# A change to a kernel

A Trainium2 kernel in raw Bass. Each change is traced through the code before it is run; then its result is given, and at the end why.

## The inputs

From the reference program:

~~~python
D_MODEL = 1024
BATCH = 1
SEQ = 256
DEPTH = 2
GRID_W = 64
CTX_LEN = 256
N_MIXERS = 3
CHUNK = 64
EPS = 1e-6
ALPHA = (2 * DEPTH) ** 0.25
BETA = (8 * DEPTH) ** -0.25
M_INNER = 2 * D_MODEL
M_HEADS = 4
M_DV = M_INNER // M_HEADS
M_DQK = M_DV // 2
M_CONV = 3
A_HEADS = 8
A_QLORA = 384
A_KVLORA = 256
A_DNOPE = 128
A_DROPE = 64
A_DV = 128
ROPE_BASE = 10000.0
Q_BLOCK = 128
G_HEADS = 4
G_DK = D_MODEL // (2 * G_HEADS)
G_DV = D_MODEL // G_HEADS
G_RANK = 16
G_TAU = 16.0
FFN_DIM = 2816
FFN_CONV = 3
D_MIX = D_MODEL
N_MIXERS_2 = 4
GROUP_W = D_MIX // N_MIXERS_2
N_PARTS = 10
D_IN = N_PARTS * GROUP_W
CONV_A_K = 31
DIFF_HEADS = 4
DIFF_DQK = GROUP_W // (2 * DIFF_HEADS)
DIFF_DV = 2 * DIFF_DQK
ROPE_HALF = DIFF_DQK // 2
CHUNK_2 = 128
SG_GROUPS = 4
SG_DIM = GROUP_W // SG_GROUPS
CONV_D_K = 3
D_FF = 4 * D_MODEL
_drawn_inputs = setup_inputs
def setup_inputs(seed=0):
    out = dict(first_inputs(seed))
    for name, value in second_inputs(seed + 1).items():
        if name != "x":
            out[name + "_2"] = value
    return out
def setup_inputs(seed=0):
    import zlib
    import numpy as np
    out = dict(_drawn_inputs(seed))
    spreads = {}
    factors = {'ada_b': 3.916,
     'ffn_conv_b': 8.0,
     'm_conv_b': 6.625,
     'm_norm_g': 8.0,
     'a_w_dq': 8.0,
     'a_q_norm': 8.0,
     'a_w_uq': 8.0,
     'a_w_dkv': 4.399,
     'a_kv_norm': 8.0,
     'a_w_ukv': 3.143,
     'a_w_out': 4.073,
     'conv_a_b_2': 8.0,
     'ln_a_g_2': 7.239,
     'ln_a_b_2': 64.0,
     'lam_q1_2': 3.938,
     'lam_k1_2': 5.672,
     'lam_q2_2': 8.0,
     'lam_k2_2': 8.0,
     'subln_g_2': 7.194,
     'sg_ln_g_2': 7.737,
     'sg_ln_b_2': 64.0,
     'sg_b_2': 7.562,
     'norm2_g_2': 3.477}
    for name, (base, spread) in spreads.items():
        noise = np.random.default_rng([zlib.crc32(name.encode()), seed]).standard_normal(out[name].shape)
        drawn = base * np.exp(spread * noise) if base else spread * noise
        out[name] = jnp.asarray(drawn.astype(out[name].dtype))
    for name, factor in factors.items():
        out[name] = (out[name] * factor).astype(out[name].dtype)
    return out
~~~

## The kernel

This version passes the check below. Parts that the changes do not touch are left out, as marked.

~~~python
import math
from contextlib import ExitStack
import numpy as np
import concourse.bass as bass
from concourse import mybir
F32 = mybir.dt.float32
F32R = mybir.dt.float32r
ALU = mybir.AluOpType
ACT = mybir.ActivationFunctionType
AX_X = mybir.AxisListType.X
P = 128
D = 1024
DT = D // P
CTX = 256
T = 512
LAT = slice(CTX, T)
# ... lines 17 to 19 left out
FFN_T = 22
MLA_H = 8
RING = 4
BANKS = 4
UNIT = 1024
LINE = 512
OFF_LINE = 16
LEAD = 2
CONV_TAPS = 11
ADA_LAYER = 6 * D // P
ADA0 = 2 * D // P
ADA_RING = 2
MLA_SCALE = 192 ** -0.5
DIFF_SCALE = 32 ** -0.5
# ... lines 34 to 40 stand in the diff
def rng(full):
    return slice(0, T) if full else LAT
def span(*starts, width=P):
    return np.concatenate([np.arange(s, s + width) for s in starts])
class Linear:
    def __init__(self, name, source, k_tiles, groups, full=True, token_major=False, freed_by="act", row0=0,
                 kc=None, order=None):
# ... lines 48 to 50 left out
        self.kc = kc or UNIT // self.width
# ... lines 52 to 72 left out
    both = [(k, j) for i in range(19) for k, j in ((i, 1), (12 + i, 0))]
# ... lines 74 to 83 left out
        for half in range(2):
# ... lines 85 to 111 left out
        for half in range(2):
# ... lines 113 to 141 left out
LIN, PHASES, UNITS, TILES, ADA_MACS = plan()
hid0 = {"f0": 0, "f1": 22, "g0": 44, "g1": 76}
def ada_conds(f):
    layer, m = divmod(f, ADA_LAYER)
# ... lines 146 to 176 left out
def two_stacks(nc, A):
    with ExitStack() as ctx:
        def sb(name, shape, dt=F32, stack=ctx, line=32):
            return stack.enter_context(nc.sbuf_tensor(name, shape, dt, align_bytes=line))
        sems = {}
        def sem(name):
            if name not in sems:
                sems[name] = ctx.enter_context(nc.semaphore(name))
            return sems[name]
        mod_dot = sb("mod_dot", [P, 2, 48, 2])
        ones = sb("ones", [P, P])
        ident = sb("ident", [P, P])
        vec1 = sb("vec1", [P, NV1])
        cond = sb("cond", [P, 2, 8, 2])
        mod = sb("mod", [P, 2, 48, 2])
        small = sb("small", [P, 64])
        eps = sb("eps", [P, 1])
        raw = sb("raw", [P, RING, UNIT], line=LINE)
        w_hi = sb("w_hi", [P, RING, UNIT], F32R)
        w_lo = sb("w_lo", [P, RING, UNIT], F32R)
        ada_ring = sb("ada_ring", [P, ADA_RING, D])
        ada_junk = sb("ada_junk", [P, D])
        crow = sb("crow", [P, 2, D])
# ... lines 200 to 202 left out
        xv = sb("xv", [P, 16 * T])
        X = xv[:, 0:8 * T].rearrange("p (t n) -> p t n", n=T)
        TMP = xv[:, 8 * T:16 * T].rearrange("p (t n) -> p t n", n=T)
        V = xv[:, :].rearrange("p (s e) -> p s e", e=4 * T)
        MEAN, RSTD = TMP[:, 6], TMP[:, 7]
        with ExitStack() as st:
            m_hi = sb("m_hi", [P, 16, T], F32R, st, LINE)
            with ExitStack() as inner:
                qk = sb("qk", [P, 16, T], F32, inner)
            hs = sb("hs", [P, 16, T], F32R, st)
            wgt = sb("wgt", [P, 8 * T], F32, st)
            rows = sb("rows", [P, T], F32, st)
            with ExitStack() as inner:
# ... lines 216 to 222 stand in the diff
        mneg = wgt[:, 3840:3872].rearrange("p (d b h) -> p d b h", d=2, b=4)
        floor = wgt[:, 3872:3904].rearrange("p (d b h) -> p d b h", d=2, b=4)
        den = wgt[:, 3904:3912].rearrange("p (d b) -> p d b", d=2)
        inv = wgt[:, 3912:3920].rearrange("p (d b) -> p d b", d=2)
        hsq = wgt[:, 3920:3924]
        hrs = wgt[:, 3924:3928]
        def hs_hi(i):
            return hs[:, hs_tile(i), :]
        def gated(h, b):
            if h % 2 == 0:
                return og[:, 12 + b, :]
# ... lines 234 to 245 left out
        with ExitStack() as st:
            vec2 = sb("vec2", [P, NV2], F32, st)
            h_hi = sb("h_hi", [P, 8, T], F32R, st, LINE)
            h_lo = sb("h_lo", [P, 8, T], F32R, st)
# ... lines 250 to 252 left out
            with ExitStack() as inner:
# ... lines 254 to 263 left out
                vm = sb("vm", [P, 4, D], F32, inner)
# ... lines 265 to 278 left out
        PS = ctx.enter_context(nc.psum_tensor("PS", [P, 8, T], F32))
# ... lines 280 to 285 left out
        def columns_at(tensor, i, full, cols=slice(0, T)):
            return tensor[:, i, cols] if full else packed(tensor, i)
        def SQ(n):
            return TMP[:, 4 + n % 2]
        def out_bank(h):
            return 7 if h == MLA_H - 1 else 2 + h % 2
        def turned_probs(h):
# ... lines 293 to 305 stand in the diff
                    sp.wait_ge(sem("w_split"), u - RING + 1)
                n = A["units_width"][u]
                sp.dma_start(raw[:, w_slot(u), 0:n], A["weights"][u, :, 0:n]).then_inc(sem(f"raw_in{w_slot(u)}"), 16)
                if u == 0:
                    for i in range(2):
                        sp.dma_start(MT[:, 4 * i:4 * i + 4, :], A["x0"][:, 4 * i:4 * i + 4, :]).then_inc(sem(f"x0_in{i}"), 16)
                while ada_out < len(ADA_MACS) and (ada_out < ADA_RING or ADA_MACS[ada_out - ADA_RING][0] + RING - 1 <= u):
                    if ada_out >= ADA_RING:
                        sp.wait_ge(sem("ada_mac"), ada_steps(ada_out - ADA_RING + 1))
                    slot = ada_out % ADA_RING
                    sp.dma_start(ada_ring[:, slot, :], A["ada"][ada_out]).then_inc(sem(f"ada_in{slot}"), 16)
                    ada_out += 1
            sp.wait_ge(sem("out_done"), 16)
        @block.gpsimd
        def _(pool):
            pool.wait_ge(sem("h_lo"), 8)
            for i, half in enumerate((h0_hi, h0_lo)):
                pool.dma_start(A["h0_spill"][:, 8 * i:8 * i + 8, :], half[:]).then_inc(sem("h0_out"), 16)
            pool.wait_ge(sem("up_c"), 16)
            pool.dma_start(gate_w[:], A["gate_w"]).then_inc(sem("gate_w_in"), 16)
            pool.wait_ge(sem("h0_out"), 32)
            last = LIN["qk"].u0 + 28
            for c in range(4):
                _, _, _, what, value = UNITS[last + c]
                pool.wait_ge(sem(what), value)
                pool.dma_start(m_hi[:, 4 * c:4 * c + 4, :], A["h0_spill"][:, 4 * c:4 * c + 4, :]).then_inc(sem(f"h0_in{c}"), 16)
            for h in range(NH):
                for i in range(8):
                    d, b = divmod(i, 4)
                    pool.wait_ge(sem("expw"), 8 * h + i + 1)
                    lo, hi = w_span(b)
                    if (d, b) == (1, 1):
                        ap, at = WD[:, d, lo + P:hi], 0
                    else:
                        ap, at = WD[:, d, hi - CTX:hi], (b % 2) * P
# ... lines 341 to 345 left out
            pool.dma_start(X[:, :, :], A["x0"]).then_inc(sem("x_in"), 16)
            pool.wait_ge(sem("ada_mac"), ada_steps(BLOCK_MACS))
            pool.dma_start(crow[:].rearrange("p v k -> p (v k)"), A["crow"][1:2, :].broadcast_to([P, 2 * D])).then_inc(sem("crow_in1"), 16)
            pool.wait_ge(sem("tile_done"), LIN["dkv"].t0)
            pool.dma_start(vec2[:], A["vec2"]).then_inc(sem("vec2_in"), 16)
            pool.dma_start(arope[:], A["arope"]).then_inc(sem("arope_in"), 16)
            pool.dma_start(arot[:], A["arot"]).then_inc(sem("arope_in"), 16)
            pool.wait_ge(sem("h_lo"), 8 * 3)
            pool.dma_start(X[:, :, 0:CTX], A["ctx2"]).then_inc(sem("ctx2_in"), 16)
            for l in range(2):
                pool.wait_ge(sem("tile_done"), LIN["zg1" if l else "kv0"].t0)
                for name, dst, src in (("drope", drope, A["drope"]), ("drot", drot, A["drot"]), ("sgw", sgw, A["sgw"][l])):
                    pool.dma_start(dst[:], src).then_inc(sem("mix_in"), 16)
                for g in range(4):
                    pool.dma_start(sgb[64 * (g % 2):64 * (g % 2) + 64, g // 2, :],
                                   A["sgb"][l, g:g + 1, :].broadcast_to([64, P])).then_inc(sem("mix_in"), 16)
            pool.wait_ge(sem("final"), 8)
            pool.dma_start(A["out"], X[:, :, LAT]).then_inc(sem("out_done"), 16)
        @block.tensor
# ... lines 365 to 385 stand in the diff
                    pe.wait_ge(sem(what), value)
                r = rng(ph.full)
                for g in range(FRONT.get(name, 0), len(ph.groups)):
                    for c, ks in enumerate(ph.chunks):
                        u = ph.u0 + g * ph.nch + c
                        s = w_slot(u)
                        pe.wait_ge(sem("w_split"), u + 1)
                        for m in range(ph.tpg):
                            t = ph.t0 + g * ph.tpg + m
                            if c == 0 and t >= BANKS:
                                freed, n = TILES[t - BANKS]
                                pe.wait_ge(sem(f"free_{freed}"), n)
                            for kk, k in enumerate(ks):
                                if each and g == 0 and m == 0:
                                    pe.wait_ge(sem(each[0]), each[1] + k + 1)
                                if ph.token_major:
                                    at = slice(kk * ph.width, (kk + 1) * ph.width)
                                    pairs = [(hi(k)[:, m * P:(m + 1) * P], w_hi[:, s, at]),
                                             (hi(k)[:, m * P:(m + 1) * P], w_lo[:, s, at]),
                                             (lo(k)[:, m * P:(m + 1) * P], w_hi[:, s, at])]
                                    out = PS[:, t % BANKS, 0:ph.width]
                                else:
                                    at = slice(kk * ph.width + m * P, kk * ph.width + (m + 1) * P)
                                    pairs = [(w_hi[:, s, at], hi(k)), (w_hi[:, s, at], lo(k)), (w_lo[:, s, at], hi(k))]
                                    out = PS[:, t % BANKS, r]
                                for i, (a, b) in enumerate(pairs):
                                    mm = pe.matmul(out, a, b, start=(k == 0 and i == 0),
                                                   stop=(k == ph.k_tiles - 1 and i == 2))
                            if c == ph.nch - 1:
                                mm.then_inc(sem("tile_done"), 1)
                            elif m == ph.tpg - 1:
                                mm.then_inc(sem("unit_used"), 1)
                        if between:
                            between(g, c)
                    if behind:
                        behind(g)
            def front(names, hi, lo, each):
                r = rng(LIN[names[0]].full)
                parts = [(LIN[name], g, m) for name in names for g in range(FRONT[name]) for m in range(LIN[name].tpg)]
                def products(ph, g, m, k):
                    t, c = ph.t0 + g * ph.tpg + m, k // ph.kc
                    u = ph.u0 + g * ph.nch + c
                    if m == 0 and k % ph.kc == 0:
                        pe.wait_ge(sem("w_split"), u + 1)
                    if k == 0 and t >= BANKS:
                        freed, n = TILES[t - BANKS]
                        pe.wait_ge(sem(f"free_{freed}"), n)
                    at = k % ph.kc * ph.width + m * P
                    w = (w_hi[:, w_slot(u), at:at + P], w_lo[:, w_slot(u), at:at + P])
                    for i, (a, b) in enumerate(((w[0], hi(k)), (w[0], lo(k)), (w[1], hi(k)))):
                        mm = pe.matmul(PS[:, t % BANKS, r], a, b, start=(k == 0 and i == 0), stop=(k == 7 and i == 2))
                    if k == 7:
                        mm.then_inc(sem("tile_done"), 1)
                    elif m == ph.tpg - 1 and k % ph.kc == ph.kc - 1:
                        mm.then_inc(sem("unit_used"), 1)
                for k in range(OUTER):
                    pe.wait_ge(sem(each[0]), each[1] + k + 1)
                    for ph, g, m in parts:
                        products(ph, g, m, k)
                for ph, g, m in parts:
                    for k in range(OUTER, 8):
                        if (ph, g, m) == parts[0]:
                            pe.wait_ge(sem(each[0]), each[1] + k + 1)
                        products(ph, g, m, k)
# ... lines 450 to 459 left out
            def keep_busy(n, bank=7):
                for _ in range(n):
                    pe.matmul(PS[:, bank, LAT][:, 0:P], ones[:], ones[:], start=True, stop=True)
            def residual_product(name, hi, lo, full, mean, **more):
                r = rng(full)
                if mean:
                    n, width = nln[0], T if full else CTX
                    def first_sum(g):
                        if g == 1:
                            pe.wait_ge(sem("tiles_added"), nacc[0] + 1)
                            pe.matmul(PS[:, 4, r], ones[:], MEAN[:, r], start=True, stop=True).then_inc(sem("shift_sum"), 1)
                    linear(name, hi, lo, behind=first_sum, **more)
# ... lines 472 to 475 left out
                    pe.matmul(PS[:, 4, r], ones[:], MEAN[:, r], start=True, stop=False)
# ... lines 477 to 479 left out
                    pe.matmul(PS[:, 5, r], ones[:], RSTD[:, r], start=True, stop=False)
                    pe.wait_ge(sem("free_dve"), LIN[name].free0 + 8)
                    pe.matmul(PS[:, 4, r], ones[:], X[:, 7, r], start=False, stop=True).then_inc(sem("xsum"), 1)
                    pe.wait_ge(sem("sq_made"), nsq[0])
                    pe.matmul(PS[:, 5, r], ones[:], SQ(nsq[0] - 1)[:, 0:width], start=False, stop=True).then_inc(sem("sq_used"), 1)
                else:
                    linear(name, hi, lo, **more)
# ... lines 487 to 490 left out
                    pe.matmul(PS[:, 5, r], ones[:], RSTD[:, r], start=True, stop=True).then_inc(sem("xsum"), 1)
                if name != "g1out1":
                    keep_busy(({True: 14, False: 8} if mean else {True: 14, False: 7})[full])
            pe.wait_ge(sem("cond"), 1)
            first_modulation()
            h0 = (lambda k: h0_hi[:, k, :], lambda k: h0_lo[:, k, :])
            mx = (lambda k: m_hi[:, k, :], lambda k: m_lo[:, k, :])
            heads = (hs_hi, lambda k: m_lo[:, k, :])
# ... lines 499 to 505 stand in the diff
                for k in range(16):
                    w = slice(k * 16, (k + 1) * 16)
                    for i, (a, b) in enumerate(((gate_hi, m_hi), (gate_hi, m_lo), (gate_lo, m_hi))):
                        mm = pe.matmul(PS[0:16, 4, :], a[:, w], b[:, k, :], start=(k == 0 and i == 0), stop=(k == 15 and i == 2))
                mm.then_inc(sem("gate_mm"), 1)
            def gate_rows():
                pe.wait_ge(sem("gate_all"), 1)
                for q in range(4):
                    at = 8 * (q % 2) + 4 * (q // 2)
                    pe.matmul(PS[0:4, 4 + q, :], ident[0:16, at:at + 4], gate_all[:], start=True, stop=True)\
                        .then_inc(sem("gate_rows"), 1)
            def gate_columns():
                pe.wait_ge(sem("gate_m"), 1)
                pe.wait_ge(sem("gate_pre"), 4)
                for i in range(4):
                    for b in range(4):
                        at = 16 * i + 4 * b
                        mm = pe.transpose(PS[:, 4, at:at + 4], gates[:, 2 + i, b * P:(b + 1) * P], ident[0:4, 0:4])
# ... lines 524 to 531 left out
            keep_busy(18)
            linear("qk", *mx, each=("xc_lo", 0), behind=behind_qk)
            def gate_tile(h, b):
                ph, n = LIN["og"], 4 * h + b
# ... lines 536 to 564 left out
            def turn_weights(h):
                for b in range(4):
# ... lines 567 to 570 left out
                    lo, _ = w_span(b)
# ... lines 572 to 596 left out
            pe.wait_ge(sem("free_act"), LIN["qk"].free0 + 16)
# ... lines 598 to 683 left out
            for l in range(2):
# ... lines 685 to 727 left out
                def keys_and_values():
                    pe.wait_ge(sem("free_act"), zp.free0)
                    pe.wait_ge(sem("lam_prod"), l + 1)
                    pe.matmul(PS[:, 6, 0:2], ones[0:32, :], small[0:32, 48:50], start=True, stop=True).then_inc(sem("lam_mm"), 1)
# ... lines 732 to 869 left out
        def _(act):
            nsplit, nsq, nsd, chain = [0], [0], [0], [0]
            def split_to(n):
                while nsplit[0] < min(n, len(UNITS)):
                    u = nsplit[0]
                    s, w = w_slot(u), A["units_width"][u]
                    act.wait_ge(sem(f"raw_in{s}"), 16 * (u // RING + 1))
                    if u >= RING:
                        act.wait_ge(sem(UNITS[u - RING][3]), UNITS[u - RING][4])
                    act.activation(w_hi[:, s, 0:w], raw[:, s, 0:w], ACT.Copy).then_inc(sem("w_hi"), 1)
                    nsplit[0] += 1
# ... lines 881 to 888 left out
            def square(ap, width, bias=0.0):
                if nsq[0] >= 2:
                    act.wait_ge(sem("sq_used"), nsq[0] - 1)
                act.activation(SQ(nsq[0])[:, 0:width], ap, ACT.Square, bias=bias).then_inc(sem("sq_made"), 1)
                nsq[0] += 1
            def root(ap, bank, cols, count, xsum=None):
                if xsum:
                    act.wait_ge(sem("xsum"), xsum)
                else:
                    act.wait_ge(sem("sq_used"), nsq_after[nsd[0]])
                nsd[0] += 1
# ... lines 900 to 921 stand in the diff
                act.wait_ge(sem(f"crow_in{blk}"), 16)
                act.activation(crow[:].rearrange("p v k -> p (v k)"), crow[:].rearrange("p v k -> p (v k)"),
                               ACT.Silu).then_inc(sem("crow"), 1)
                act.preload_act_table_set(LN_EXP)
            def silu_xc(i):
                act.wait_ge(sem("free_dve"), LIN["up"].free0 + i + 1)
                act.activation(qk[:, i, :], MT[:, i % 4, :], ACT.Silu).then_inc(sem("up_c"), 1)
            def up(i, t):
# ... lines 930 to 933 left out
            phase("up", up)
# ... lines 935 to 945 left out
            ph = LIN["qk"]
            for i in range(16):
                act.activation(m_hi[:, i, :], qk[:, i, :], ACT.Copy).then_inc(sem("xc_hi"), 1)
                if i % 4 == 3:
                    split_to(ph.u0 + LEAD + i // 4 + 1)
            def q_or_k(i, t):
# ... lines 952 to 954 left out
                act.activation(qk[:, i, :], PS[:, t % BANKS, :], ACT.Copy, scale=1.0 if i < 8 else 1.0 / 16)\
                    .then_inc(sem("free_act"), 1)
                if i == 5:
# ... lines 958 to 960 left out
                    act.activation(gates[:, 4:6, :], gates[:, 4:6, :], ACT.Ln, bias=1.0).then_inc(sem("gate_ln"), 1)
# ... lines 962 to 965 left out
                if i == 13:
                    act.wait_ge(sem("gcol_t"), 1)
                    act.activation(wgt[:, 3872:3904], PS[:, 4, 32:64], ACT.Exp, scale=-1.0).then_inc(sem("floor"), 1)
            phase("qk", q_or_k)
            def sigmoid(h, b):
# ... lines 971 to 975 left out
                act.wait_ge(sem("tile_done"), LIN["og"].t0 + n + 1)
                act.activation(gated(h, b), PS[:, 6 + n % 2, :], ACT.Sigmoid).then_inc(sem("free_act"), 1)
            def decays(h):
                for i in range(8):
                    d, b = divmod(i, 4)
                    lo, hi = w_span(b)
# ... lines 982 to 997 left out
            def head_norm(h):
                act.wait_ge(sem("hrs"), h + 1)
                for b in range(4):
                    act.activation(gated(h, b), gated(h, b), ACT.Identity, scale=hrs[:, b:b + 1]).then_inc(sem("hs_norm"), 1)
            def head_hi(h, banks):
                for e in range(4):
# ... lines 1004 to 1006 left out
                    act.activation(hs_hi(i), PS[:, banks[e], :], ACT.Identity, scale=vec1[:, g:g + 1]).then_inc(sem("hs_hi"), 1)
            og = LIN["og"]
            for h in range(NH):
# ... lines 1010 to 1017 left out
                for b in range(4):
                    lo, hi = w_span(b)
                    act.activation(WD[:, 0, lo:hi], WD[:, 0, lo:hi], ACT.Identity, scale=inv[:, 0, b:b + 1]).then_inc(sem("wscale"), 1)
# ... lines 1021 to 1034 left out
            def centred(name, full, n, following=None):
# ... lines 1036 to 1049 left out
                act.activation(TMP[:, 1, r], PS[:, 4, r], ACT.Square, scale=1.0 / D).then_inc(sem("d2"), 1)
                act.wait_ge(sem("lvar"), n + 1)
                nsd[0] += 1
                act.activation(RSTD[:, r], RSTD[:, r], ACT.Ln, bias=eps[:]).then_inc(sem("var"), 1)
                act.wait_ge(sem("var"), nsd[0])
                act.activation(RSTD[:, r], RSTD[:, r], ACT.Exp, scale=-0.5).then_inc(sem("rstd"), 1)
            def h_tiles(n_h, full, chunk, par, following=None):
                for t in range(8):
                    if following and t == 2:
                        split_to(LIN[following].u0 + RING)
                    act.wait_ge(sem("h_made"), 8 * n_h + t + 1)
                    for i, (c, v) in enumerate(halves(full)):
                        ins = act.activation(columns_at(h_hi, t, full, c), TMP[:, t % 4, c], ACT.Identity,
                                             bias=mod[:, par, 8 * chunk + t, v:v + 1])
                    ins.then_inc(sem("h_hi"), 1)
# ... lines 1065 to 1069 left out
            def residual_bias(n, t, cols, bias):
                act.wait_ge(sem("xn"), 8 * n + t + 1)
                act.activation(X[:, t, cols], X[:, t, cols], ACT.Identity, bias=bias).then_inc(sem("xb"), 1)
            def conv_ffn(tag, full, n):
                r = rng(full)
                for half in range(2):
                    ph = LIN[f"{tag}in{half}"]
                    split_to(ph.u0 + ph.nch + LEAD)
                    for f in range(11):
                        act.wait_ge(sem("free_dve"), ph.free0 + 2 * f + 1)
                        act.activation(TMP[:, 2 + f % 2, r], TMP[:, f % 2, r], ACT.Silu).then_inc(sem("sg"), 1)
# ... lines 1081 to 1089 left out
            def mlp(tag, full):
                r = rng(full)
                for half in range(2):
                    ph = LIN[f"{tag}in{half}"]
                    base = hid0[tag] + 16 * half
                    def hi(i):
# ... lines 1096 to 1119 left out
            for t in range(2):
                act.wait_ge(sem("free_act"), LIN["dkv"].free0 + t + 1)
                square(ckv[:, t, :], T)
            def c_hi(i):
                act.wait_ge(sem("c_made"), i + 1)
                dst, src = (ckv_hi[:, i, :], ckv[:, i, :]) if i < 2 else (cq_hi[:, i - 2, :], cq[:, i - 2, :])
                act.activation(dst, src, ACT.Copy).then_inc(sem("c_hi"), 1)
# ... lines 1127 to 1141 left out
            def att_copy(i):
# ... lines 1143 to 1145 left out
                dst = turned_probs(i // 2).rearrange("p a (b q) -> p (a b) q", q=CTX)[:, :, (i % 2) * P:(i % 2 + 1) * P]
# ... lines 1147 to 1152 left out
            for i in range(16):
                act.wait_ge(sem("att_nb"), i + 1)
                c = ATT_COL[i % 3]
                act.activation(TMP[:, ATT_TMP[i % 3], :], PS[:, ATT_BANK[i % 3], :], ACT.Exp, bias=small[:, c:c + 1], scale=MLA_SCALE,
                               accum_out=small[:, c + 1:c + 2]).then_inc(sem("att_e"), 1)
# ... lines 1158 to 1190 left out
            for l in range(2):
# ... lines 1192 to 1194 left out
                if l:
                    phase("zg1", copy_to(lambda i: z[:, (0, 2, 1, 3)[i], LAT], False))
                    for j in range(2):
                        act.wait_ge(sem("free_act"), LIN["zg1"].free0 + 2 * j + 2)
# ... lines 1199 to 1213 left out
                def exponentials(i):
# ... lines 1215 to 1217 left out
                    for x in range(len(blocks)):
                        for j in range(2):
                            e, cols = len(blocks) * j + x, slice(x * CTX, x * CTX + T // len(blocks))
                            ins = act.activation(probs[:, i % 2, j, cols], PS[:, 2 + j, cols], ACT.Exp, bias=small[:, c + 4 + e:c + 5 + e], scale=DIFF_SCALE,
                                                 accum_out=small[:, c + 8 + e:c + 9 + e])
                    ins.then_inc(sem("att_e"), 1)
                def first_scaled(i):
# ... lines 1225 to 1227 left out
                    for x in range(nb):
                        ap = probs[:, i % 2, 0, x * CTX:x * CTX + T // nb]
                        ins = act.activation(ap, ap, ACT.Identity, scale=small[:, c + 12 + x:c + 13 + x])
                    ins.then_inc(sem("att_sc"), 1)
                def root_ln(ap, bank, count):
                    act.wait_ge(sem("sq_used"), nsq_after[nsd[0]])
                    nsd[0] += 1
                    act.activation(ap, PS[:, bank, r], ACT.Ln, scale=1.0 / count, bias=eps[:]).then_inc(sem("var"), 1)
                def root_exp(ap, k):
                    act.wait_ge(sem("var"), k)
                    act.activation(ap, ap, ACT.Exp, scale=-0.5).then_inc(sem("rstd"), 1)
# ... lines 1239 to 1244 left out
                for at, i in enumerate(Z_STEPS[l]):
# ... lines 1246 to 1255 left out
                    if i == 0:
# ... lines 1257 to 1261 left out
                        act.activation(small[:, 50:52], PS[:, 6, 0:2], ACT.Exp).then_inc(sem("lam_exp"), 1)
# ... lines 1263 to 1273 left out
                    if i == 12:
                        act.wait_ge(sem("st_t"), l + 1)
                        for k in (range(2) if full else range(1, 2)):
                            ins = act.activation(stok[:, 2 * k:2 * k + 2, :].rearrange("p s e -> p (s e)"),
                                                 PS[:, 4 + k, :], ACT.Copy)
                        ins.then_inc(sem("stok"), 1)
# ... lines 1280 to 1319 left out
                for j in range(2):
# ... lines 1321 to 1323 left out
                    act.activation(TMP[:, (5 + j) % 4, r], conv[:, j, r], ACT.Silu, bias=vec2[:, b:b + 1],
                                   scale=vec2[:, g:g + 1]).then_inc(sem("conv_y"), 1)
# ... lines 1326 to 1334 left out
        def _(dve):
            nstep = [0]
            nsplit, nvar, chain, nmean, ny, natt, nmod = [0], [0], [0], [0], [0], [0], [0]
            dve.memset(eps[:], EPS).then_inc(sem("eps"), 1)
            def split_to(n):
                while nsplit[0] < min(n, len(UNITS)):
                    u = nsplit[0]
                    s, w = w_slot(u), A["units_width"][u]
                    dve.wait_ge(sem("w_hi"), u + 1)
                    dve.tensor_tensor(w_lo[:, s, 0:w], raw[:, s, 0:w], w_hi[:, s, 0:w].bitcast(F32), ALU.subtract)\
                        .then_inc(sem("w_split"), 1)
                    nsplit[0] += 1
                    for i, (at, f) in enumerate(ADA_MACS):
                        if at == u:
                            modulation_unit(i, f)
            def modulation_unit(n, f):
                layer, m = divmod(f, ADA_LAYER)
                dve.wait_ge(sem(f"ada_in{n % ADA_RING}"), 16 * (n // ADA_RING + 1))
                dve.wait_ge(sem("crow"), layer // 2 + 1)
# ... lines 1354 to 1356 left out
                for v in range(nv):
                    dve.scalar_tensor_tensor(out=ada_junk[:] if v < nv - 1 else w, in0=w, scalar=1.0, in1=crow[:, v, :],
                                             op0=ALU.mult, op1=ALU.mult, accum_out=mod_dot[:, layer % 2, m, v:v + 1])\
# ... lines 1360 to 1375 left out
                dve.wait_ge(sem("rstd"), nvar[0])
            def mean(count, cols):
                nmean[0] += 1
                dve.wait_ge(sem("xsum"), nmean[0])
                dve.tensor_scalar(MEAN[:, cols], PS[:, 4, cols], 1.0 / count, None, ALU.mult).then_inc(sem("dve_chain"), 1)
                dve.wait_ge(sem("dve_chain"), chained())
            def modulation(layer, lo, hi, nv=2, gains=()):
# ... lines 1383 to 1391 stand in the diff
                    sums = mod_dot[:, par, lo:hi, 0:nv]
                bias = vec[:, at + lo:at + hi].rearrange("p (m v) -> p m v", v=1).broadcast_to([P, hi - lo, nv])
                dve.tensor_tensor(mod[:, par, lo:hi, 0:nv], sums, bias, ALU.add).then_inc(sem("mod_read"), 1)
                nmod[0] += 1
                dve.wait_ge(sem("mod_read"), nmod[0])
                for chunk in (1, 4):
                    if lo <= 8 * chunk < hi:
                        scale = mod[:, par, 8 * chunk:8 * chunk + 8, 0:nv]
                        dve.tensor_scalar(scale, scale, 1.0, None, ALU.add).then_inc(sem("dve_chain"), 1)
                        dve.wait_ge(sem("dve_chain"), chained())
                        if gains:
                            g = gains[chunk // 3]
                            gain = vec2[:, g:g + 8].rearrange("p (m v) -> p m v", v=1).broadcast_to([P, 8, nv])
                            dve.tensor_tensor(scale, scale, gain, ALU.mult).then_inc(sem("dve_chain"), 1)
                            dve.wait_ge(sem("dve_chain"), chained())
            def affine(par, chunk, col, nv):
                scale, shift = (mod[:, par, 8 * c:8 * c + 8, 0:nv] for c in (chunk + 1, chunk))
                gain, bias = (vec1[:, V1[name] + col:V1[name] + col + 8] for name in ("ln_g", "ln_b"))
                wide = lambda v: v.rearrange("p (m v) -> p m v", v=1).broadcast_to([P, 8, nv])
                part = small[:, 24:24 + 8 * nv].rearrange("p (m v) -> p m v", v=nv)
                for out, a, b, op in ((part, scale, wide(bias), ALU.mult), (shift, shift, part, ALU.add),
                                      (scale, scale, wide(gain), ALU.mult)):
                    dve.tensor_tensor(out, a, b, op).then_inc(sem("dve_chain"), 1)
                    dve.wait_ge(sem("dve_chain"), chained())
                for at, v in ((24, gain), (32, bias)):
                    dve.tensor_scalar(small[:, at:at + 8], v, ALPHA, None, ALU.mult).then_inc(sem("dve_chain"), 1)
# ... lines 1418 to 1427 stand in the diff
                        dve.wait_ge(sem("first_dot"), 2 * m + v)
                    dve.scalar_tensor_tensor(out=w if v else ada_junk[:], in0=w, scalar=1.0, in1=crow[:, v, :],
                                             op0=ALU.mult, op1=ALU.mult, accum_out=mod_dot[:, 0, 8 + m, v:v + 1])\
                        .then_inc(sem("first_dot"), 1)
            dve.wait_ge(sem("first_dot"), 16)
            def first_lo(t):
# ... lines 1434 to 1451 stand in the diff
            def segments(ap):
                return ap.rearrange("p (s n) -> p s n", n=CTX)
            def conv3(dst, src, taps, bias=None, last=None):
                d, s = segments(dst), segments(src)
                if bias is not None:
                    dve.tensor_scalar(dst, src, taps[1], bias, ALU.mult, ALU.add).then_inc(sem("dve_chain"), 1)
                    dve.wait_ge(sem("dve_chain"), chained())
                else:
                    dve.tensor_scalar(dst, src, taps[1], None, ALU.mult).then_inc(sem("dve_chain"), 1)
# ... lines 1461 to 1464 left out
                ins = dve.scalar_tensor_tensor(out=d[:, :, 0:CTX - 1], in0=s[:, :, 1:], scalar=taps[2],
                                               in1=d[:, :, 0:CTX - 1], op0=ALU.mult, op1=ALU.add)
                if last:
                    ins.then_inc(sem(last), 1)
                else:
                    ins.then_inc(sem("dve_chain"), 1)
# ... lines 1471 to 1473 left out
            def up(i, t):
# ... lines 1475 to 1478 left out
                if i == 0:
                    dve.wait_ge(sem("h_lo"), 8)
                if i - 3 > 0:
                    dve.wait_ge(sem("up_c"), i - 3)
                taps = [col(vec1, V1["m_conv_w"] + 16 * k + i) for k in range(3)]
                conv3(MT[:, i % 4, :], PS[:, b, :], taps, col(vec1, V1["m_conv_b"] + i), last="free_dve")
            phase("up", up)
# ... lines 1486 to 1551 left out
            def head_weights(h):
                for i in range(8):
                    d, b = divmod(i, 4)
                    lo, hi = w_span(b)
# ... lines 1556 to 1571 left out
                for b in range(4):
                    lo, hi = w_span(b)
                    first = P if b == 1 else 0
                    dve.wait_ge(sem("wscale"), 4 * h + b + 1)
                    dve.scalar_tensor_tensor(out=WD[:, 0, lo + first:hi], in0=WD[:, 1, lo + first:hi], scalar=inv[:, 1, b:b + 1],
                                             in1=WD[:, 0, lo + first:hi], op0=ALU.mult, op1=ALU.add).then_inc(sem("wsum"), 1)
            def head_gated(h):
                for b in range(4):
                    dve.wait_ge(sem("pv"), 4 * h + b + 1)
                    dve.wait_ge(sem("free_act"), LIN["og"].free0 + 4 * h + b + 1)
# ... lines 1582 to 1601 left out
            def residual(name, full, par, chunk, adds=None):
# ... lines 1603 to 1630 left out
                def evacuate(i, t):
# ... lines 1632 to 1640 left out
                    for c, v in halves(full):
                        ins = dve.scalar_tensor_tensor(out=X[:, i, c], in0=PS[:, t % BANKS, c], scalar=scalar(par, chunk, i, v),
                                                       in1=X[:, i, c], op0=ALU.mult, op1=ALU.add)
                    ins.then_inc(sem("free_dve"), 1)
# ... lines 1645 to 1666 left out
            def h_tiles(n_h, full, par, chunk, n_ln=None, following=None):
                def lo(t):
                    dve.wait_ge(sem("h_hi"), 8 * n_h + t + 1)
                    for c, v in halves(full):
                        ins = dve.scalar_tensor_tensor(out=columns_at(h_lo, t, full, c), in0=TMP[:, t % 4, c], scalar=scalar(par, chunk, t, v),
                                                       in1=columns_at(h_hi, t, full, c).bitcast(F32), op0=ALU.add, op1=ALU.subtract)
                    ins.then_inc(sem("h_lo"), 1)
                for t in range(8):
                    if t >= 4:
                        dve.wait_ge(sem("h_lo"), 8 * n_h + t - 3)
                    if n_ln is not None:
                        dve.wait_ge(sem("xd"), 8 * n_ln + t + 1)
                    for c, v in halves(full):
                        ins = dve.scalar_tensor_tensor(out=TMP[:, t % 4, c], in0=X[:, t, c], scalar=scalar(par, chunk + 1, t, v),
                                                       in1=RSTD[:, c], op0=ALU.mult, op1=ALU.mult)
                    ins.then_inc(sem("h_made"), 1)
# ... lines 1683 to 1707 left out
            def conv_ffn(tag, layer, full):
                r = rng(full)
                for half in range(2):
                    ph = LIN[f"{tag}in{half}"]
                    base = hid0[tag] + 11 * half
                    def lo(f):
# ... lines 1714 to 1717 left out
                    for f in range(11):
# ... lines 1719 to 1721 left out
                        bias = col(vec1, V1["ffn_conv_b"] + layer * FFN_T + tile)
# ... lines 1723 to 1742 left out
            h_tiles(1, True, 0, 3, 0, "f0in0")
# ... lines 1744 to 1749 left out
            h_tiles(2, True, 1, 0, 1, "dkv")
# ... lines 1751 to 1754 left out
            def c_lo(i):
                dve.wait_ge(sem("c_hi"), i + 1)
                dst, src, hi = (ckv_lo, ckv, ckv_hi) if i < 2 else (cq_lo, cq, cq_hi)
                j = i if i < 2 else i - 2
                dve.tensor_tensor(dst[:, j, :], src[:, j, :], hi[:, j, :].bitcast(F32), ALU.subtract).then_inc(sem("c_lo"), 1)
# ... lines 1760 to 1794 left out
            def mla_probs(i):
                c, slot = ATT_COL[i % 3], ATT_TMP[i % 3]
                dve.wait_ge(sem("att_e"), i + 1)
                dve.reciprocal(small[:, c + 3:c + 4], small[:, c + 1:c + 2]).then_inc(sem("dve_chain"), 1)
# ... lines 1799 to 1805 left out
            for i in range(17):
                if i < 16:
                    c = ATT_COL[i % 3]
                    dve.wait_ge(sem("att_s"), i + 1)
                    dve.tensor_reduce(small[:, c + 2:c + 3], PS[:, ATT_BANK[i % 3], :], AX_X, ALU.max).then_inc(sem("dve_chain"), 1)
# ... lines 1811 to 1851 left out
            def mlp(tag, full, par):
                r = rng(full)
                for half in range(2):
                    name = f"{tag}in{half}"
                    base = hid0[tag] + 16 * half
                    def lo(i):
# ... lines 1858 to 1871 left out
            for l in range(2):
# ... lines 1873 to 1892 left out
                def convolve(count):
                    for _ in range(min(count, len(taps))):
                        k, j = taps.pop(0)
                        dst, src = segments(conv[:, j, r]), glu[:, j, seqs, k:k + CTX]
                        w = col(vec2, V2["conv_a_w_2"] + (31 * l + k) * 2 + j)
                        if k == 0:
                            ins = dve.tensor_scalar(dst, src, w, col(vec2, V2["conv_a_b_2"] + 2 * l + j), ALU.mult, ALU.add)
                        else:
                            dve.wait_ge(sem("tap"), 60 * l + last[j])
                            ins = dve.scalar_tensor_tensor(out=dst, in0=src, scalar=w, in1=dst, op0=ALU.mult, op1=ALU.add)
# ... lines 1903 to 1916 left out
                    dve.tensor_scalar(small[:, 53:54], small[:, 52:53], -lam_init, None, ALU.add).then_inc(sem("lam"), 1)
# ... lines 1918 to 1920 left out
                    dve.wait_ge(sem("lam"), l + 1)
# ... lines 1922 to 1936 left out
                def differences(i):
# ... lines 1938 to 1940 left out
                    for x in range(nb):
                        p0, p1 = (probs[:, i % 2, j, x * CTX:x * CTX + T // nb] for j in range(2))
                        ins = dve.scalar_tensor_tensor(out=p0, in0=p1, scalar=small[:, c + 12 + nb + x:c + 13 + nb + x], in1=p0,
# ... lines 1944 to 1981 left out
                for at, i in enumerate(Z_STEPS[l]):
# ... lines 1983 to 2028 left out
                    if i == 13:
# ... lines 2030 to 2032 left out
                        for j in range(2):
                            dve.wait_ge(sem("sg_mm"), 2 * l + j + 1)
                            bias = sgb[:, j, :].rearrange("p (c q) -> p c q", c=1).broadcast_to([P, n // P, P])
# ... lines 2036 to 2100 left out
def kernel(**inputs):
# ... lines 2102 to 2114 left out
    shift, scale = a["ada_w"][0][:, :D], a["ada_w"][0][:, D:2 * D]
    ada0 = np.concatenate([part.reshape(4, 2, P, UNIT).transpose(0, 2, 1, 3).reshape(4, P, 2 * UNIT)
# ... lines 2117 to 2119 left out
    cond = np.stack([np.stack([a["c" + s].reshape(8, P), a["c_ctx" + s].reshape(8, P)]) for s in ("", "_2")])
# ... lines 2121 to 2148 left out
    A = {"units_width": widths}
    in_map = {}
    for name, array in arrays.items():
        in_map[f"in_{name}"] = array
        A[name] = nc.dram_tensor(f"in_{name}", array.shape, F32, kind="ExternalInput").ap()
    A["h0_spill"] = nc.dram_tensor("h0_spill", (P, 16, T), F32R, kind="Internal").ap()
    A["out"] = nc.dram_tensor("out_0", (P, 8, CTX), F32, kind="ExternalOutput").ap()
# ... lines 2156 to 2158 left out
~~~

## The check

Each version is built for the chip and then run in the instruction-level simulator with its race detector on. The run must end, and the outputs must be finite and agree with the reference within bounds. A version can fail by a data race, a semaphore race, a deadlock, NaN or inf, wrong values, a read of memory that it has not written, or a refusal by the build. The simulator fills memory that was never written with NaN and refuses most reads of bytes that still belong to an earlier tile.

## Change 1, to the kernel above

~~~diff
--- before.py
+++ after.py
@@ -34,7 +34,7 @@
 ADA_PACE = {"og": (1, 1), "up": (0, 1), "v": (1, 1), "qk": (1, 1), "mo": (1, 1), "f1": (0, 1), "z0": (0, 1), "z1": (0, 1),
             "g0out0": (1, 1), "kv0": (0, 1), "f0out0": (1, 1), "dq": (0, 1), "uqn": (0, 1),
             "uqr": (0, 1), "aout": (0, 1), "ukv": (1, 1), "g0out1": (1, 1)}
-FRONT = {"f0in0": 2, "dkv": 1, "dkr": 1, "wo0": 2, "wo1": 2, "zg1": 2, "kv0": 2, "g0in0": 2, "g1in0": 2}
+FRONT = {"up": 1, "f0in0": 2, "dkv": 1, "dkr": 1, "wo0": 2, "wo1": 2, "zg1": 2, "kv0": 2, "g0in0": 2, "g1in0": 2}
 OUTER = 6
 def halves(full):
     return [(slice(0, CTX), 1), (LAT, 0)] if full else [(LAT, 0)]
@@ -216,7 +216,6 @@
                 m_lo = sb("m_lo", [P, 16, T], F32R, inner, LINE)
             with ExitStack() as inner:
                 og = sb("og", [P, 16, T], F32, inner)
-        cond_row = og[0:1, 0:4, :].rearrange("p t n -> p (t n)")
         shift_row = og[0:2, 8:10, :].rearrange("p t n -> p (t n)")
         MT = wgt[:, :].rearrange("p (t n) -> p t n", n=T)
         WD = wgt[:, 0:3072].rearrange("p (d n) -> p d n", d=2)
@@ -293,13 +292,18 @@
             return ckv if h % 2 else TMP[:, 2:4, :]
         @block.sync
         def _(sp):
-            for name, tile in (("cond", cond[:]), ("ones", ones[:]), ("ident", ident[:]), ("vec1", vec1[:]),
-                               ("bg", small[0:4, 0:4]), ("lam", small[0:32, 56:64])):
-                sp.dma_start(tile, A[name]).then_inc(sem("consts_in"), 16)
-            sp.dma_start(cond_row, A["crow"][0:1, :]).then_inc(sem("crow_in0"), 16)
-            for i in (4, 0, 5, 1, 6, 2, 7, 3):
-                dst = (xv[:] if i < 4 else qk[:].rearrange("p t n -> p (t n)"))[:, (i % 4) * 2 * UNIT:(i % 4 + 1) * 2 * UNIT]
-                sp.dma_start(dst, A["ada0"][i]).then_inc(sem(f"ada0_in{i}"), 16)
+            sp.dma_start(cond[:], A["cond"]).then_inc(sem("cond_in"), 16)
+            sp.dma_start(crow[:].rearrange("p v k -> p (v k)"), A["crow"][0:1, :].broadcast_to([P, 2 * D])).then_inc(sem("crow_in0"), 16)
+            for i in range(4):
+                pair = slice(i * 2 * UNIT, (i + 1) * 2 * UNIT)
+                sp.dma_start(qk[:].rearrange("p t n -> p (t n)")[:, pair], A["ada0"][4 + i]).then_inc(sem(f"scale_in{i}"), 16)
+                for k in (2 * i, 2 * i + 1):
+                    sp.dma_start(xv[:, k * UNIT:(k + 1) * UNIT], A["ada0"][i][:, (k % 2) * UNIT:(k % 2 + 1) * UNIT])\
+                        .then_inc(sem(f"shift_in{k}"), 16)
+                if i == 0:
+                    for name, tile in (("ones", ones[:]), ("ident", ident[:]), ("vec1", vec1[:]), ("bg", small[0:4, 0:4]),
+                                       ("lam", small[0:32, 56:64])):
+                        sp.dma_start(tile, A[name]).then_inc(sem("consts_in"), 16)
             ada_out = 0
             for u in range(len(UNITS)):
                 if u >= RING:
@@ -365,21 +369,20 @@
         def _(pe):
             nsq, ncall, nacc, nln = [0], [0], [0], [0]
             def first_modulation():
-                pe.wait_ge(sem("crow_in0"), 16)
-                for q in range(4):
-                    mm = pe.matmul(PS[:, q, :], ones[0:1, :], cond_row[:, q * T:(q + 1) * T], start=True, stop=True)
-                mm.then_inc(sem("crow_mm"), 1)
                 for k in range(8):
-                    pe.wait_ge(sem(f"ada0_in{k // 2}"), 16)
+                    pe.wait_ge(sem(f"shift_in{k}"), 16)
                     for half in range(2):
                         at = k * UNIT + half * T
                         mm = pe.matmul(PS[0:2, 4 + half, :], cond[:, 0, k, :], xv[:, at:at + T], start=(k == 0), stop=(k == 7))
                         if k == 7:
                             mm.then_inc(sem("shift_mm"), 1)
-                for m in range(8):
-                    pe.wait_ge(sem("shift_row"), m // 4 + 1)
-                    mm = pe.transpose(PS[:, 7, 2 * m:2 * m + 2], shift_row[:, m * P:(m + 1) * P], ident[0:2, 0:2])
-                mm.then_inc(sem("ada_sum"), 1)
+                pe.wait_ge(sem("consts_in"), 80)
+                for half in range(2):
+                    pe.wait_ge(sem("shift_row"), half + 1)
+                    for m in range(4 * half, 4 * half + 4):
+                        mm = pe.transpose(PS[:, 6 + half, 2 * m:2 * m + 2], shift_row[:, m * P:(m + 1) * P], ident[0:2, 0:2])
+                    mm.then_inc(sem("ada_sum"), 1)
+                keep_busy(14, 3)
             def linear(name, hi, lo, ready=(), each=None, behind=None, between=None):
                 ph = LIN[name]
                 for what, value in ready:
@@ -499,7 +502,8 @@
             hx = lambda full: (lambda k: columns_at(h_hi, k, full), lambda k: columns_at(h_lo, k, full))
             hl = (lambda k: h_hi[:, k, LAT], lambda k: h_lo[:, k, LAT])
             hid = lambda full: (lambda k: columns_at(hid_hi, k, full), lambda k: columns_at(hid_lo, k, full))
-            linear("up", *h0, each=("h_lo", 0))
+            front(("up",), *h0, ("h_lo", 0))
+            linear("up", *h0)
             linear("v", *mx, each=("up_lo", 0))
             def gate_products():
                 pe.wait_ge(sem("gate_wlo"), 1)
@@ -900,22 +904,29 @@
                 act.activation(ap, PS[:, bank, cols], ACT.Ln, scale=1.0 / count, bias=eps[:]).then_inc(sem("var"), 1)
                 act.wait_ge(sem("var"), nsd[0])
                 act.activation(ap, ap, ACT.Exp, scale=-0.5).then_inc(sem("rstd"), 1)
-            act.wait_ge(sem("consts_in"), 96)
-            act.wait_ge(sem("eps"), 1)
+            act.wait_ge(sem("cond_in"), 16)
             act.activation(cond[:].rearrange("p a b c -> p (a b c)"), cond[:].rearrange("p a b c -> p (a b c)"),
                            ACT.Silu).then_inc(sem("cond"), 1)
-            act.wait_ge(sem("crow_mm"), 1)
-            for q in range(4):
-                ins = act.activation(crow[:, q // 2, (q % 2) * T:(q % 2 + 1) * T], PS[:, q, :], ACT.Silu)
-            ins.then_inc(sem("crow"), 1)
+            act.wait_ge(sem("crow_in0"), 16)
+            act.activation(crow[:].rearrange("p v k -> p (v k)"), crow[:].rearrange("p v k -> p (v k)"), ACT.Silu)\
+                .then_inc(sem("crow"), 1)
+            split_to(1)
             for half in range(2):
                 act.wait_ge(sem("shift_mm"), half + 1)
                 act.activation(shift_row[:, half * T:(half + 1) * T], PS[0:2, 4 + half, :], ACT.Copy).then_inc(sem("shift_row"), 1)
-            split_to(1)
             for t in range(8):
-                act.wait_ge(sem("h_made"), t + 1)
+                if t % 2:
+                    act.wait_ge(sem(f"x0_in{t // 4}"), 16)
+                    act.wait_ge(sem("mod_read"), 2 + t // 4)
+                    for c, v in halves(True):
+                        ins = act.activation(MT[:, t, c], MT[:, t, c], ACT.Identity, bias=mod[:, 0, t, v:v + 1],
+                                             scale=mod[:, 0, 8 + t, v:v + 1])
+                    ins.then_inc(sem("odd_made"), 1)
+                    act.wait_ge(sem("odd_made"), t // 2 + 1)
+                else:
+                    act.wait_ge(sem("h_made"), t + 2)
                 act.activation(h0_hi[:, t, :], MT[:, t, :], ACT.Copy).then_inc(sem("h_hi"), 1)
-                if t == 3:
+                if t == 2:
                     split_to(2)
             split_to(RING)
             def silu_rows(blk):
@@ -1383,9 +1394,9 @@
                 par = layer % 2
                 vec, at = (vec1, V1["ada_b"]) if layer < 2 else (vec2, V2["ada_b_2"])
                 at += 48 * par
-                if layer == 0 and lo == 0:
-                    dve.wait_ge(sem("ada_sum"), 1)
-                    sums = PS[:, 7, 0:2 * hi].rearrange("p (m v) -> p m v", v=2)
+                if layer == 0 and hi <= 8:
+                    dve.wait_ge(sem("ada_sum"), hi // 4)
+                    sums = PS[:, 6 + lo // 4, 2 * lo:2 * hi].rearrange("p (m v) -> p m v", v=2)
                 else:
                     if nstep[0]:
                         dve.wait_ge(sem("ada_mac"), nstep[0])
@@ -1418,10 +1429,9 @@
                     dve.wait_ge(sem("dve_chain"), chained())
             def scalar(par, chunk, t, v):
                 return mod[:, par, 8 * chunk + t, v:v + 1]
-            dve.wait_ge(sem("cond"), 1)
             dve.wait_ge(sem("crow"), 1)
             for m in range(8):
-                dve.wait_ge(sem(f"ada0_in{4 + m // 2}"), 16)
+                dve.wait_ge(sem(f"scale_in{m // 2}"), 16)
                 w = qk[:].rearrange("p t n -> p (t n)")[:, m * UNIT:(m + 1) * UNIT]
                 for v in range(2):
                     if m + v:
@@ -1434,18 +1444,22 @@
                 dve.wait_ge(sem("h_hi"), t + 1)
                 dve.tensor_tensor(h0_lo[:, t, :], MT[:, t, :], h0_hi[:, t, :].bitcast(F32), ALU.subtract)\
                     .then_inc(sem("h_lo"), 1)
+            dve.wait_ge(sem("consts_in"), 80)
             modulation(0, 8, 16)
             split_to(1)
-            modulation(0, 0, 8)
-            for t in range(8):
+            modulation(0, 0, 4)
+            for t in range(0, 8, 2):
+                if t == 4:
+                    modulation(0, 4, 8)
                 if t % 4 == 0:
                     dve.wait_ge(sem(f"x0_in{t // 4}"), 16)
                 for c, v in halves(True):
                     ins = dve.tensor_scalar(MT[:, t, c], MT[:, t, c], scalar(0, 1, t, v), scalar(0, 0, t, v), ALU.mult, ALU.add)
-                ins.then_inc(sem("h_made"), 1)
+                ins.then_inc(sem("h_made"), 2)
                 if t:
                     first_lo(t - 1)
-                if t == 4:
+                first_lo(t)
+                if t == 2:
                     split_to(2)
             first_lo(7)
             split_to(RING)
~~~

### Trace

1. The hunks, in order.
 - `FRONT` gains `"up": 1`.
 - `cond_row` goes.
 - SP: `cond_in`, broadcast `crow`, `scale_in0..3` into `qk`, `shift_in0..7` into `xv`, and five constants on `consts_in`.
 - PE: the four `crow` matmuls go. Transposes are split over banks 6 and 7 with two `ada_sum` increments, and `keep_busy(14, 3)` is added.
 - PE: `front(("up",))`, then `linear("up")`.
 - ACT: new start waits, Silu in place on `crow`, `split_to(1)` moved earlier, and odd tiles of `MT` made with `odd_made`.
 - DVE: `modulation` reads bank `6 + lo // 4`. The `cond` wait goes and `scale_in` is used. A wait for `consts_in` 80 is added. `modulation` runs as (8,16), (0,4), (4,8), only even tiles are made, and `h_made` rises by 2.

2. Loads. The old shift pair i went to `xv[:, i*2048:(i+1)*2048]`. Now k=2i and 2i+1 take source halves `(k % 2) * UNIT`: k=0 gives columns 0:1024 of ada0[0], and k=7 gives 1024:2048 of ada0[3], into `xv` 7168:8192. That is the same image. The scale pair i uses `A["ada0"][4 + i]`, and DVE reads unit m under `scale_in{m // 2}`: m=7 waits on scale_in3. PE waits `shift_in{k}` per k. Each semaphore has one DMA and its full 16.

3. `crow`. Was the old PE broadcast the same layout? It put q//2 as v and (q%2)*512 as k, which is the flat row order "p (v k)". The new DMA uses the form GpSimd already uses for row 1. It is a plain fp32 copy, 128 partitions outermost on the destination, and legal from SP. ACT waits `crow_in0` 16 before Silu, and DVE waits `crow` 1.

4. Constants. Five DMAs make 80. They share a semaphore in flight, but both printed waits ask for the full sum, and the Trainium skill (DMA: Bandwidth & Descriptors) says only the full increment means the data landed. PE uses `ident` and `ones` only after its wait, because the shift matmuls use `cond` and `xv`. DVE reads `vec1` after its wait. ACT has no wait of its own; its first `mod_read` wait (value 2) follows DVE's wait, so later use of `vec1` is ordered. A `consts_in` wait in left-out lines cannot be seen.

5. The removed ACT wait on `eps`. Is the later `bias=eps[:]` unordered? The memset is DVE's first instruction, and ACT waits `mod_read` 2 before tile 1. That increment comes from a DVE instruction behind many chained waits on a FIFO engine. The Ln reads come later still. Ordered. The removed DVE wait on `cond` covered nothing DVE reads there: it reads `crow` and `qk`.

6. PE transposes. half 0: m=0..3, bank 6, columns 0:8, `ada_sum`=1. half 1: m=4..7, bank 7, columns 8:16, `ada_sum`=2. DVE (0,4): waits hi//4=1, reads bank 6 columns 0:8. (4,8): waits 2, reads bank 6+1=7, columns 8:16. The call (8,16) has hi=16 and takes the `mod_dot` branch. While DVE reads bank 6, PE writes 7, so no bank conflict. `keep_busy` on bank 3 has no reader, and tile 3 of `up` overwrites it on PE with `start=True`.

7. `mod`. `mod_read` becomes 1, 2, 3. The +1 on chunk 1 runs in the (8,16) call and is waited on through `dve_chain` before (0,4), so `mod_read` 2 implies a finished scale. ACT waits `2 + t // 4`: 2 for t=1,3 and 3 for t=5,7. Shift columns 4:8 are ready at 3. DVE writing `mod` 4:8 while ACT reads 1 or 3 touches other bytes. A left-out wait with a fixed `mod_read` number would shift by one; the printed DVE wait uses `nmod[0]`.

8. Tiles by hand.
 - DVE t=0: `h_made`=2; ACT t=0 waits 2, `h_hi`=1; DVE first_lo(0).
 - ACT t=1: `odd_made`=1, waited as t//2+1=1, `h_hi`=2.
 - DVE t=2: `h_made`=4, first_lo(1), first_lo(2). ACT t=2 waits 4, then `split_to(2)`.
 - t=4: DVE runs (4,8) and waits `x0_in1`, `h_made`=6, first_lo(3) and (4). ACT t=3 needed only `mod_read` 2.
 - t=6: `h_made`=8; ACT t=7: `odd_made`=4; the final first_lo(7) gives `h_lo`=8.

 Totals of `h_made`, `h_hi` and `h_lo` stay 8, so later 8*n offsets hold. The ACT formula is MT*mod[8+t]+mod[t], the same affine as DVE's, with [P,1] pointers. The in-place result is waited on before the Copy.

9. Cycle between engines? DVE `split_to(1)` waits `w_hi` 1, and ACT's `split_to(1)` now comes before `shift_row`; it needs only raw unit 0, which SP issues without a wait. DVE `split_to(2)` waits for ACT's split at t=2, reachable after `h_made` 4. No cycle.

10. Could `h0_hi` share bytes with `shift_row`, which PE may still be reading for half 1 when ACT writes tile 0? The `h0` placement is left out. `shift_row` lies in `og` tiles 8:10, whose stack alternates with `m_lo`. `m_lo` is the low part of `up`'s result, needed from `("up_lo", 0)`, while `h0` is still read by `up`. So `h0` sits elsewhere unless the passing code broke itself.

11. `front` for `up`. With k_tiles 8, k=0..5 run over all m of group 0, then k=6,7 per m. With kc=2, `unit_used` rises at k=1,3,5 on the last m, and k=7 gives `tile_done`: the same increments as `linear`. With kc=4 it rises once, at k=3. At most four tiles are open, one bank each, t<4 needs no free wait, and every group has its own `start`. Units 2 and 3 are split after first_lo(7), which waits on nothing that PE issues in `front`. `linear("up")` then starts at g=1 through `FRONT.get`. Whether `up` has a custom `kc`, or `plan()` reads `FRONT`, is left out.

12. Later overwrites. DVE's `up` waits `h_lo` 8 before `MT[:, 0]`. `silu_xc` writes `qk` after `free_dve`, behind all dots. V and X in `xv` come after PE's shift reads. Semaphores grow by about five net; the total cannot be formed.

13. Weighing: no printed line yields a fault. The riskiest new access is ACT's odd-tile read of `mod` and write of `MT`, closed by `act.wait_ge(sem("mod_read"), 2 + t // 4)` with the x0 wait, and for DVE by `h_hi`. What remains is left-out placement and counts. The forecast is a pass.

Verdict before the run: it passes the check (chance of passing: 85 in 100).

### Result

The version passed the check. It also gave the right result on a Trainium2 chip.

## Why change 1 passed

A near version failed with a data race:

~~~text
PsumBankConflict: PSUM bank conflict (core 0): PE WRITE(PS) and the earlier DVE READ(PS) both use PSUM bank 7, partitions 0-31, and nothing orders them: the earlier instruction is DVE instruction #21 and engine PE is only synchronized with DVE instructions through #0.
Prior Instruction I-18057 : DVE TensorTensor wait:S[ada_sum]>=1 out=[dt.float32@mod_set:[[192, 128], [1, 8]]] in=[dt.float32@PS_set+3584:[[4096, 128], [1, 8]], dt.float32@vec1_set:[[421, 128], [1, 4], [0, 2]]] op=AluOpType.add  update:S[mod_read]++1
[cut]
~~~

From that version to this one:

~~~diff
--- before.py
+++ after.py
@@ -381,7 +381,7 @@
                     pe.wait_ge(sem("shift_row"), half + 1)
                     for m in range(4 * half, 4 * half + 4):
-                        mm = pe.transpose(PS[:, 7, 2 * m:2 * m + 2], shift_row[:, m * P:(m + 1) * P], ident[0:2, 0:2])
+                        mm = pe.transpose(PS[:, 6 + half, 2 * m:2 * m + 2], shift_row[:, m * P:(m + 1) * P], ident[0:2, 0:2])
                     mm.then_inc(sem("ada_sum"), 1)
-                keep_busy(14)
+                keep_busy(14, 3)
             def linear(name, hi, lo, ready=(), each=None, behind=None, between=None):
                 ph = LIN[name]
@@ -1397,5 +1397,5 @@
                 if layer == 0 and hi <= 8:
                     dve.wait_ge(sem("ada_sum"), hi // 4)
-                    sums = PS[:, 7, 2 * lo:2 * hi].rearrange("p (m v) -> p m v", v=2)
+                    sums = PS[:, 6 + lo // 4, 2 * lo:2 * hi].rearrange("p (m v) -> p m v", v=2)
                 else:
                     if nstep[0]:
~~~

The risk is the split of the shift transposes into two halves: DVE may read the first half as soon as `ada_sum` is 1, while PE goes on without waiting for that read. In the near version both halves, and `keep_busy(14)` through its default `bank=7`, wrote bank 7. The message names the DVE `TensorTensor` that waits `S[ada_sum]>=1` and reads `PS_set+3584`; 3584/512 is bank 7, columns 0 to 7. The part printed does not name the PE instruction: likely a half-1 transpose, with the filler matmuls equally unordered.

Disjoint columns do not help. The rule, from the message and from the Trainium skill (PSUM), goes by bank and 32-partition quadrant. The skill says such an overlap raises an error on the chip and can return wrong data.

Here `PS[:, 6 + half, 2 * m:2 * m + 2]` puts half 0 in bank 6 and half 1 in bank 7. `PS[:, 6 + lo // 4, 2 * lo:2 * hi]` reads them there after `ada_sum` 1 and 2, and `keep_busy(14, 3)` fills bank 3, which nobody is reading. The bank 7 read comes after the last transpose. The next bank 7 writer in print, `keep_busy(18)`, stands behind PE's waits for `h_lo` up to 8, which DVE raises after that read.

The trace in hindsight. The forecast was right. Step 6 decided it: bank 6 for columns 0:8, bank 7 for columns 8:16, filler in bank 3. It did not spell out what orders the bank 7 read before the next bank 7 write; PE's `h_lo` waits do. Step 10 (where `h0_hi` lies), step 11 (`kc` of `up`, tiles per group, whether `plan()` reads `FRONT`) and part of step 12 (the semaphore total, later writes to `xv`) rested on left-out lines. The pass in the check settles these for this build; the right result on the chip agrees.

To carry over. When one PSUM hand-over is split so that the reader starts on the first half, check that everything the writer still issues before a wait for something the reader raises after that read, warm-up matmuls with a default bank included, goes to another bank or other quadrants; disjoint columns are not enough.
